# A change to a kernel

A Trainium2 kernel in raw Bass. Each change is traced through the code before it is run; then its result is given, and at the end why.

## The inputs

From the reference program:

~~~python
D_MODEL = 2048
BATCH = 1
SEQ = 256
DEPTH = 1
DEC_BATCH = 8
DEC_SEQ = 16
PAST_LEN = 256
CHUNK = 64
SWA_WIDTH = D_MODEL // 2
GLA_WIDTH = D_MODEL - SWA_WIDTH
SWA_HEAD_DIM = 64
SWA_HEADS = SWA_WIDTH // SWA_HEAD_DIM
SWA_KV_HEADS = max(1, SWA_HEADS // 8)
SWA_GROUP = SWA_HEADS // SWA_KV_HEADS
WINDOW = 128
WINDOW_CHUNKS = WINDOW // CHUNK
BAND = (WINDOW_CHUNKS + 1) * CHUNK
GLA_HEADS = 4
GLA_DV = GLA_WIDTH // GLA_HEADS
GLA_DK = GLA_DV // 2
GLA_GATE_RANK = 16
GLA_GATE_NORM = 16.0
GLA_BLOCK = 16
N_GROUPS = 4
EXPERTS_PER_GROUP = 8
N_EXPERTS = N_GROUPS * EXPERTS_PER_GROUP
TOP_K = 2
EXPERT_HIDDEN = D_MODEL // 4
MOE_BLOCK = 128
N_MOD = 6
EPS = 1e-6
NEG_INF = -1e30
IN_SIZES = (SWA_HEADS * SWA_HEAD_DIM, SWA_KV_HEADS * SWA_HEAD_DIM, SWA_KV_HEADS * SWA_HEAD_DIM,
            GLA_HEADS * GLA_DK, GLA_HEADS * GLA_DK, GLA_HEADS * GLA_DV, GLA_HEADS * GLA_DV,
            GLA_GATE_RANK)
D_IN = sum(IN_SIZES)
~~~

The reference program's inputs, by name, type and shape:

~~~text
x_prompt: float32 [1, 256, 2048]
x_sample: float32 [8, 16, 2048]
cache_swa_k: float32 [1, 8, 128, 2, 64]
cache_swa_v: float32 [1, 8, 128, 2, 64]
state_gla: float32 [1, 8, 4, 128, 256]
c_prompt: float32 [1, 2048]
c_sample: float32 [8, 2048]
g_mix_norm: float32 [1, 2048]
g_ffn_norm: float32 [1, 2048]
w_ada: float32 [1, 2048, 12288]
b_ada: float32 [1, 12288]
w_in: float32 [1, 2048, 4368]
attn_sinks: float32 [1, 16]
w_gla_gate: float32 [1, 16, 512]
b_gla_gate: float32 [1, 512]
g_gla_norm: float32 [1, 256]
w_out: float32 [1, 2048, 2048]
w_router_group: float32 [1, 2048, 4]
b_router_group: float32 [1, 4]
w_router_expert: float32 [1, 2048, 32]
b_router_expert: float32 [1, 32]
w_expert_gate: float32 [1, 32, 2048, 512]
w_expert_up: float32 [1, 32, 2048, 512]
w_expert_down: float32 [1, 32, 512, 2048]
g_final: float32 [2048]
~~~

## The kernel

This version passes the check below. Parts that the changes do not touch are left out, as marked.

~~~python
from contextlib import ExitStack
import concourse.bass as bass
from concourse import mybir
from concourse.alu_op_type import AluOpType as ALU
ACT = mybir.ActivationFunctionType
AX = mybir.AxisListType
F32 = mybir.dt.float32
I32 = mybir.dt.int32
U32 = mybir.dt.uint32
P = 128
D = 2048
KC = D // P
NT = 3
TOK = NT * P
NMOD = 6
DEC_B, DEC_T = 8, 16
# ... lines 17 to 23 left out
QN = 512
EPS = 1e-6
BIG = 4096.0
NEG = -1e30
# ... lines 28 to 39 stand in the diff
    if not isinstance(n, int) or n > 0:
        eng.wait_ge(sem, n)
# ... lines 42 to 51 left out
class Chain:
    def __init__(self, eng, sem):
        self.eng, self.sem, self.n, self.extra, self.at = eng, sem, 0, 0, 0
    def __call__(self, ins):
        ins.then_inc(self.sem, 1)
        self.n += 1
        self.eng.wait_ge(self.sem, self.extra + self.n)
    def count(self, ins):
        ins.then_inc(self.sem, 1)
        self.n += 1
    def wait(self):
        self.eng.wait_ge(self.sem, self.extra + self.n)
    def loop_from_one(self, per):
        self.n -= per
    def enter(self, i, per):
        self.at, self.per, self.extra = self.n, per, i * per
    def leave(self, times):
        assert self.n - self.at == self.per, (self.n - self.at, self.per)
        self.n, self.extra = self.at + times * self.per, 0
def encoder_step(nc, A, O):
    with ExitStack() as ctx:
        def sb(name, shape, dt=F32):
            return ctx.enter_context(nc.sbuf_tensor(name, shape, dt))
        def sem(name):
            return ctx.enter_context(nc.semaphore(name))
        ring = sb("ring", [P, RING * D])
        xbuf = sb("xbuf", [P, NT * D])
        hbuf = sb("hbuf", [P, KC * TOK])
        zbuf = sb("zbuf", [P, 16 * TOK])
        dbuf = sb("dbuf", [P, 2 * D])
        kva = sb("kva", [P, NT, 256])
        modr = sb("modr", [P, NMOD, QN])
        low = sb("low", [P, 1024])
        abT = low[:, 0:TOK]
# ... lines 86 to 89 left out
        ident = sb("ident", [P, P])
# ... lines 91 to 111 left out
        bank = [ctx.enter_context(nc.psum_tensor(f"bank{i}", [P, QN], F32)) for i in range(8)]
# ... lines 113 to 115 left out
        def unit(s):
            return ring[:, s * D:(s + 1) * D]
        def unit_pair(s):
            return ring[:, s * D:(s + 2) * D]
        arena = ring[:, PRE * D:RING * D]
        x = xbuf[:, :].rearrange("p (t d) -> p t d", t=NT)
        vr = xbuf[:, :].rearrange("p (a t c) -> p a t c", a=2, t=NT)
        hT = hbuf[:, :].rearrange("p (k n) -> p k n", k=KC)
# ... lines 124 to 131 stand in the diff
        empty = arena[:, 7200:7297].bitcast(I32)
        tri_le = arena[:, 6144:6272]
        after = arena[:, 6272:6400]
        tri_gts = arena[:, 6400:6528]
# ... lines 136 to 146 left out
        PT = dbuf[:, 3072:4096].rearrange("p (u n) -> p u n", u=2)
# ... lines 148 to 155 left out
        qdm = arena[:, 2048:3072].rearrange("p (u h n) -> p u h n", u=2, h=GH)
        kks = [arena[:, 3072:3584], kk]
        levels = modr[:, 0, :]
        until, causal = modr[:, 1, 0:128], modr[:, 1, 128:256]
# ... lines 160 to 166 stand in the diff
        br = kflat[:, 576:612]
        tab_a = hbuf[:, 5120:5152].bitcast(I32)
        tab_f = hbuf[:, 5152:5248].rearrange("p (q e) -> p q e", q=3)
        gbc = dbuf[:, :].rearrange("p (q c) -> p q c", q=2)
        mul_tmp = zbuf[:, 0:1536].rearrange("p (u c) -> p u c", u=NT)
# ... lines 172 to 182 left out
        gfin = hbuf[:, 2048:4096]
# ... lines 184 to 191 stand in the diff
        mods, modT_ps, modT_sb = sem("mods"), sem("modT_ps"), sem("modT_sb")
        h_prompt, h_sample = sem("h_prompt"), sem("h_sample")
        ev_a, ev_v = sem("ev_a"), sem("ev_v")
# ... lines 195 to 203 left out
        s_st = [sem("s_st0"), sem("s_st1")]
        kv_ps, s_new, inter, sp_out = sem("kv_ps"), sem("s_new"), sem("inter"), sem("sp_out")
        osq, r_exp, og_sb, ogT_ps, ogT_sb = sem("osq"), sem("r_exp"), sem("og_sb"), sem("ogT_ps"), sem("ogT_sb")
        gbc_ps, gbc_sb = sem("gbc_ps"), sem("gbc_sb")
        x_in2, x1, x1sq, x1sum = sem("x_in2"), sem("x1"), sem("x1sq"), sem("x1sum")
# ... lines 209 to 227 left out
        ada_v = w_ada.rearrange("(k p) (m c) -> p k m c", p=P, m=NMOD)
        in_v = w_in.rearrange("(k p) c -> p k c", p=P)
        out_v = w_out.rearrange("(k p) c -> p k c", p=P)
# ... lines 231 to 246 left out
        def o_bank(t, h):
# ... lines 248 to 312 stand in the diff
                    sp.dma_start(unit_pair(j), half_v.rearrange("p e f -> p (e f)")).then_inc(loaded[j], 16)
            expert(0, True)
            with sp.Fori(1, NE) as e:
                expert(e, False)
            sp.wait_ge(ov_rdy, 1)
            n_over = sp.value_load(ov_i[0:1, 0:1], min_val=0, max_val=NOVER)
            with sp.If(n_over > 0):
                with sp.Fori(0, n_over) as i:
                    e = sp.value_load(ov_i[0:1, bass.ds(i + 1, 1)], min_val=0, max_val=NE - 1)
                    for j in range(0, UE, 2):
                        sp.wait_ge(unit_used, U_MOE + UE * (NE - 1) + UE * i + j + 2)
# ... lines 324 to 328 left out
        def _(pool):
# ... lines 330 to 378 left out
            g.iota(token[:, :, :], [[TOK, 2], [P, NT]], base=0, channel_multiplier=1, allow_small_or_imprecise_dtypes=True)
            link(g.iota(tok_i[:, :], [[TOK, 2], [P, NT]], base=0, channel_multiplier=1))
            link(g.memset(half[0:64, :], 0.0))
            link(g.memset(half[64:128, :], 1.0))
# ... lines 383 to 395 stand in the diff
            g.dma_start(wgate[16:17, :], A["b_gla_gate"]).then_inc(small_in, 16)
            g.dma_start(gheadb[:, :], A["g_gla_norm"].broadcast_to([P, DV])).then_inc(small_in, 16)
            g.dma_start(sinkb[:, :], A["attn_sinks"].broadcast_to([P, SWA_H])).then_inc(small_in, 16)
            sk = A["attn_sinks"].rearrange("a (j h u) -> u h a j", j=SWA_KV, u=2)
            for u in range(2):
                for h in range(4):
                    r = 64 * u + 16 * h
                    g.dma_start(sinks_s[r:r + 16, :], sk[u, h].broadcast_to([16, SWA_KV]),
                                allow_slow_non_contiguous=True).then_inc(small_in, 16)
# ... lines 405 to 410 left out
            def pairs(m, w):
# ... lines 412 to 418 left out
                link(g.affine_select(out=right, in_=right, compare_op=ALU.is_ge, fill=0.0, base=w,
# ... lines 420 to 426 stand in the diff
            for m, value in ((until, 1.0 / 16.0), (causal, 1.0)):
# ... lines 428 to 433 left out
            pool.wait_ge(ev_a, 1)
            pool.wait_ge(ev_v, 1)
            for name, c in (("swa_k", 0), ("swa_v", 128)):
# ... lines 437 to 443 stand in the diff
            g.dma_start(wr[:, :, GRP:], A["w_router_expert"][0].rearrange("(k p) c -> p k c", p=P)).then_inc(router_in, 16)
            g.dma_start(br[:, 0:GRP], A["b_router_group"].broadcast_to([P, GRP])).then_inc(router_in, 16)
# ... lines 446 to 452 stand in the diff
            pool.wait_ge(s_new, 2)
            g.dma_start(O["gla_state_prompt"][0, 0].rearrange("h k v -> k h v"),
                        state.rearrange("p (h v) -> p h v", h=GH)).then_inc(sp_out, 16)
            for u in range(2):
                pool.wait_ge(s_new, 2 * u + 4)
                for q in range(4):
                    g.dma_start(so_v[2 * q + u], Sin[u][:, q, :].rearrange("p (h v) -> p h v", h=GH)).then_inc(s_st[u], 16)
            pool.wait_ge(og_sb, NT)
            for t in range(2):
                g.dma_start(x[:, t, :], A["x_prompt"][0, t * P:(t + 1) * P, :]).then_inc(x_in2, 16)
# ... lines 463 to 541 left out
        def _(pe):
            mm, tr = nc.tensor.matmul, nc.tensor.transpose
            pe.wait_ge(ident_ready, 1)
            pe.wait_ge(c_in, 32)
            for k in range(KC):
# ... lines 547 to 640 stand in the diff
            for q in range(4):
# ... lines 642 to 704 left out
            for s in range(24 + 3):
                if s < 24:
                    scores(s)
                if 0 <= s - 2 < 24:
# ... lines 709 to 716 stand in the diff
            pe.wait_ge(small_in, 16 * 15)
            pe.wait_ge(o_sb, 24)
            def gate_logits(t):
                mm(bank[5 + t][:, :], abT[:, t * P:(t + 1) * P], wgate, start=True, stop=True).then_inc(lg_ps, 1)
# ... lines 721 to 798 left out
            def mixed_T(t):
                pe.wait_ge(og_sb, t + 1)
                for c in range(8):
# ... lines 802 to 808 stand in the diff
            decays(0)
# ... lines 810 to 830 left out
            def spread(m, banks, before):
                for kind in range(2):
                    for q in range(4):
                        if kind:
                            pe.wait_ge(gbc_sb, before + q + 1)
                        r = slice(32 * q, 32 * q + 32)
# ... lines 837 to 860 stand in the diff
                if n == 1:
                    pe.wait_ge(x1, 5)
# ... lines 863 to 867 left out
                mm(bank[b + 1][:, :], sel[r, n // 4, :], modr[r, 3, :], start=True, stop=True).then_inc(bc_ps, 1)
# ... lines 869 to 905 left out
            pe.wait_ge(gbc_sb, 16)
            def rows_T(u, e, gat_need):
                pe.wait_ge(gat[u], gat_need)
                rows = xg[u].rearrange("p (n c) -> p c n", c=8)
                for c in range(8):
                    last = tr(bank[c // 4][:, (c % 4) * P:(c % 4 + 1) * P], rows[:, c, :], ident[:, :])
# ... lines 912 to 918 stand in the diff
                for j in range(8):
                    expert_landed(j, e)
                    w = unit(j).rearrange("p (k f) -> p k f", k=4)
# ... lines 922 to 927 left out
                    last.then_inc(unit_used, 1)
# ... lines 929 to 966 left out
        def _(act):
# ... lines 968 to 970 left out
            def inv_rms(sq, n_done, cols, out, n):
                act.wait_ge(sq, n_done)
                af(rs[:, 0, out], stat[:, cols], ACT.Ln, scale=1.0 / n, bias=stat[:, 45:46]).then_inc(rlog, 1)
# ... lines 974 to 977 left out
            rcount = [0]
# ... lines 979 to 985 stand in the diff
                    act.wait_ge(xsq, t)
                af(hbuf[:, 0:D], x[:, t, :], ACT.Square, accum_out=stat[:, t:t + 1]).then_inc(xsq, 1)
            inv_rms(xsq, 3, slice(0, NT), slice(0, NT), D)
# ... lines 989 to 1008 stand in the diff
                    act.wait_ge(silu_sb, 1)
                af(r_tmp[t % 2], vr[:, 1, t, :], ACT.Exp, scale=-1.0).then_inc(r_exp, 1)
            for i in range(4):
                act.wait_ge(unit_used, U_V + 4 * i + 4)
                for c in range(2):
                    o = 1024 * c + QN * (i % 2)
# ... lines 1015 to 1023 stand in the diff
            act.wait_ge(kT_ps, 1)
# ... lines 1025 to 1027 left out
            for s in range(24 + 3):
# ... lines 1029 to 1036 left out
                if 0 <= s - 2 < 24:
# ... lines 1038 to 1041 left out
                    src, dst = bank[4 + r % 2], PT[:, r % 2, :]
# ... lines 1043 to 1050 left out
                if 0 <= s - 3 < 24:
                    r = s - 3
                    act.wait_ge(o_ps, r + 1)
                    src = bank[6][:, 0:P]
# ... lines 1055 to 1186 left out
        def _(dve):
            link = Chain(dve, ch_v)
            v = nc.vector
            ts, tt, stt, cp = v.tensor_scalar, v.tensor_tensor, v.scalar_tensor_tensor, v.tensor_copy
# ... lines 1191 to 1193 left out
            def refine(done, cols, out, n):
                y, m, w = (rs[:, q, out] for q in range(3))
                dve.wait_ge(rstd, done)
                link_(ts(m, stat[:, cols], 1.0 / n, EPS, ALU.mult, ALU.add))
                link_(tt(w, y, y, ALU.mult))
                link_(tt(w, w, m, ALU.mult))
# ... lines 1200 to 1248 stand in the diff
                s_ = r_tmp[t % 2]
                link(ts(s_, s_, 1.0, None, ALU.add))
# ... lines 1251 to 1253 left out
                tt(r4, r4, gheadb[:, :].unsqueeze(1).broadcast_to([P, GH, DV]), ALU.mult).then_inc(silu_sb, 1)
            for i in range(4):
                dve.wait_ge(unit_used, U_V + 4 * i + 4)
# ... lines 1257 to 1264 stand in the diff
                    for t in range(NT):
                        silu_gain(t)
            dve.wait_ge(ev_a, 1)
# ... lines 1268 to 1274 stand in the diff
            dve.wait_ge(kT_ps, 1)
            for j in range(SWA_KV):
                last = cp(kT2[:, j, :], bank[j][:, 0:TOK])
# ... lines 1278 to 1280 left out
            dve.wait_ge(small_in, 16 * 15)
# ... lines 1282 to 1305 left out
            def soft_b(s):
# ... lines 1307 to 1311 left out
                for u in range(2):
# ... lines 1313 to 1329 stand in the diff
                stt(lg[:, t, :], bank[5 + t][:, :], 0.0, lg[:, t, :], ALU.min, ALU.subtract).then_inc(lg_sb, 1)
            def decayed(t):
                q3, k3 = zT[:, 8:12, t * P:(t + 1) * P], zT[:, 12:16, t * P:(t + 1) * P]
# ... lines 1333 to 1419 left out
            dve.wait_ge(s_in[1], 64)
# ... lines 1421 to 1443 stand in the diff
            for s, (n, t, q) in enumerate(H2_STEPS):
# ... lines 1445 to 1567 left out
                    y_copy(0, i + NE, 16 * 16 + 16 * i)
# ... lines 1569 to 1575 stand in the diff
                if t < 2:
                    dve.nop().then_inc(fin_rs, 1)
                    return
                stt(x[:, t, :], x[:, t, :], rs[:, 0, t:t + 1], gfin, ALU.mult, ALU.mult).then_inc(fin_rdy, 1)
# ... lines 1580 to 1612 left out
~~~

## The check

Each version is built for the chip and then run in the instruction-level simulator with its race detector on. The run must end, and the outputs must be finite and agree with the reference within bounds. A version can fail by a data race, a semaphore race, a deadlock, NaN or inf, wrong values, a read of memory that it has not written, or a refusal by the build. The simulator fills memory that was never written with NaN and refuses most reads of bytes that still belong to an earlier tile.

## Change 1, to the kernel above

~~~diff
--- before.py
+++ after.py
@@ -28,12 +28,10 @@
 COL_KV, COL_QB, COL_VB, COL_AB = 1024, 1280, 2304, 4352
 PRE = 8
 RING = 12
-U_ADA0 = 0
-U_KVA = 2 * KC
-U_T = U_KVA + 3
-U_V = U_T + 48
-U_ADA4 = U_V + 16
-U_OUT = U_ADA4 + 32
+U_AB = 8
+U_T = U_AB + 1
+U_V = U_T + 12
+U_OUT = U_V + 16
 U_MOE = U_OUT + 16
 UE = 12
 def wait_count(eng, sem, n):
@@ -124,8 +122,9 @@
         zT = zbuf[:, :].rearrange("p (k n) -> p k n", k=16)
         crow = zbuf[0:9, 0:D]
         ctmp = dbuf[:, 2560:2704].rearrange("p (k r) -> p k r", k=KC)
-        bias = arena[:, 0:2048].rearrange("p (m c) -> p m c", m=4)
-        mix_gain = arena[:, 3072:3584]
+        brow = zbuf[0:48, 2048:2176]
+        bcol = arena[:, 7600:7648]
+        pick = arena[:, 7648:7657]
         ffn_gain = arena[:, 5120:5632]
         modT = arena[:, 7300:7588].rearrange("p (m k r) -> p m k r", m=2, k=KC)
         cT = dbuf[:, 2048:2560].rearrange("p (k r) -> p k r", k=KC)
@@ -160,7 +159,7 @@
         state = zbuf[:, 0:1024]
         pre = zbuf[:, 1024:1536].rearrange("p (h n) -> p h n", h=GH)
         Sin = [dbuf[:, :].rearrange("p (q c) -> p q c", q=4),
-               ring[:, D:3 * D].rearrange("p (q c) -> p q c", q=4)]
+               ring[:, 5 * D:7 * D].rearrange("p (q c) -> p q c", q=4)]
         r_tmp = [arena[:, 1024 * u:1024 * u + 1024] for u in range(2)]
         kflat = kva[:, :, :].rearrange("p t c -> p (t c)")
         wr = kflat[:, 0:576].rearrange("p (k c) -> p k c", k=KC)
@@ -184,8 +183,11 @@
         yk = [ring[:, 4096 * t:4096 * t + 4096].rearrange("p (k d) -> p k d", k=2) for t in range(NT)]
         sqf = ring[:, 12288:14336]
         loaded = [sem(f"loaded{s}") for s in range(RING)]
-        unit_used = sem("unit_used")
-        x_in, c_in, small_in, cache_in, bias_in = (sem(n) for n in ("x_in", "c_in", "small_in", "cache_in", "bias_in"))
+        unit_used, ada_used = sem("unit_used"), sem("ada_used")
+        x_in = [sem("x_in0"), sem("x_in1"), sem("x_in_s")]
+        c_in, small_in, cache_in, bias_in = (sem(n) for n in ("c_in", "small_in", "cache_in", "bias_in"))
+        pick_sb, mod_t = sem("pick_sb"), sem("mod_t")
+        brow_in, brow_ps, bcol_sb, part_sb, ab_sb = (sem(n) for n in ("brow_in", "brow_ps", "bcol_sb", "part_sb", "ab_sb"))
         ident_ready, gate_zero, consts = sem("ident_ready"), sem("gate_zero"), sem("consts")
         c_exp, cT_ps, cT_sb = sem("c_exp"), sem("cT_ps"), sem("cT_sb")
         xsq, xn, xT_ps, xT_sb = sem("xsq"), sem("xn"), sem("xT_ps"), sem("xT_sb")
@@ -248,65 +250,76 @@
             if t == 2:
                 return bank[GO_BANKS[h]][:, 0:DV]
             return bank[5 + h // 2][:, (h % 2) * DV:(h % 2 + 1) * DV]
-        def loads_before(s):
-            return len(range(s, U_MOE, PRE)) if s < PRE else 0
+        loads = [0] * RING
+        landing = {}
+        def w_slot(n):
+            return n % 4
+        def a_slot(n):
+            return 4 + n % 4
         block = ctx.enter_context(nc.Block())
         @block.sync
         def _(sp):
             sp.dma_start(crow[0:1, :], A["c_prompt"]).then_inc(c_in, 16)
             sp.dma_start(crow[1:9, :], A["c_sample"]).then_inc(c_in, 16)
             for t in range(2):
-                sp.dma_start(x[:, t, :], A["x_prompt"][0, t * P:(t + 1) * P, :]).then_inc(x_in, 16)
-            sp.dma_start(x[:, 2, :], A["x_sample"].rearrange("b t d -> (b t) d")).then_inc(x_in, 16)
-            def fetch(n, src, dst=None, shift=0):
-                if n >= PRE:
-                    sp.wait_ge(unit_used, n - PRE + 1 + shift)
-                dst = unit(n % PRE) if dst is None else dst
-                sp.dma_start(dst, src).then_inc(loaded[n % PRE], 16)
+                sp.dma_start(x[:, t, :], A["x_prompt"][0, t * P:(t + 1) * P, :]).then_inc(x_in[t], 16)
+            sp.dma_start(x[:, 2, :], A["x_sample"].rearrange("b t d -> (b t) d")).then_inc(x_in[2], 16)
+            sp.dma_start(brow[0:32, :], A["b_ada"][0, 0:2 * D].rearrange("(k c) -> k c", c=P)).then_inc(brow_in, 16)
+            sp.dma_start(brow[32:48, :], A["g_mix_norm"][0].rearrange("(k c) -> k c", c=P)).then_inc(brow_in, 16)
             def quad(s):
                 return unit(s).rearrange("p (k c) -> p k c", k=4)
-            for m in range(2):
-                for k in range(KC):
-                    fetch(U_ADA0 + m * KC + k, ada_v[:, k, m, :])
-            for q in range(2):
-                n = U_KVA + q
-                fetch(n, in_v[:, 8 * q:8 * q + 8, COL_KV:COL_KV + 256],
-                      unit(n % PRE).rearrange("p (k c) -> p k c", k=8))
-            n = U_KVA + 2
-            fetch(n, in_v[:, :, COL_AB:COL_AB + 16], unit(n % PRE)[:, 0:256].rearrange("p (k c) -> p k c", k=KC))
-            with sp.Fori(0, 2) as a:
-                n = U_T
-                for b in range(2):
-                    for q in range(4):
-                        fetch(n, in_v[:, 4 * q:4 * q + 4, bass.ds(a * COL_QB + QN * b, QN)], quad(n % PRE), 24 * a)
-                        n += 1
-                    for k in range(8 * b, 8 * b + 8):
-                        fetch(n, ada_v[:, k, bass.ds(a + 2, 1), :].rearrange("p m c -> p (m c)"), None, 24 * a)
-                        n += 1
-            for i in range(4):
-                for q in range(4):
-                    n = U_V + 4 * i + q
-                    c = COL_VB + QN * ((i + 2) % 4)
-                    fetch(n, in_v[:, 4 * q:4 * q + 4, c:c + QN], quad(n % PRE))
-            for m in range(2):
-                for k in range(KC):
-                    fetch(U_ADA4 + m * KC + k, ada_v[:, k, 4 + m, :])
-            for i in range(4):
-                for q in range(4):
-                    n = U_OUT + 4 * i + q
-                    if n == U_OUT + 6:
-                        sp.wait_ge(s_st[1], 64)
-                    fetch(n, out_v[:, 4 * q:4 * q + 4, QN * i:QN * i + QN], quad(n % PRE))
+            def fetch_w(n, src, dst=None):
+                if n >= 4:
+                    sp.wait_ge(unit_used, n - 3)
+                slot = w_slot(n)
+                sp.dma_start(unit(slot) if dst is None else dst, src).then_inc(loaded[slot], 16)
+                loads[slot] += 1
+                landing["w", n] = 16 * loads[slot]
+            def fetch_a(n, src, dst=None):
+                if n >= 4:
+                    sp.wait_ge(ada_used, n - 3)
+                slot = a_slot(n)
+                sp.dma_start(unit(slot) if dst is None else dst, src).then_inc(loaded[slot], 16)
+                loads[slot] += 1
+                landing["a", n] = 16 * loads[slot]
+            def fetch_row(n):
+                m, k = 2 + (n - 32) // KC, n % KC
+                fetch_a(n, ada_v[:, k, m, :])
+            for g in range(4):
+                for j in range(8):
+                    m, u = j // 4, j % 4
+                    n = 8 * g + j
+                    fetch_a(n, ada_v[:, 4 * u:4 * u + 4, m, QN * g:QN * g + QN], quad(a_slot(n)))
+                fetch_w(2 * g, in_v[:, 4 * g:4 * g + 4, 0:QN], quad(w_slot(2 * g)))
+                n = 2 * g + 1
+                fetch_w(n, in_v[:, 4 * g:4 * g + 4, COL_KV:COL_KV + 256],
+                        unit(w_slot(n))[:, 0:1024].rearrange("p (k c) -> p k c", k=4))
+            fetch_w(U_AB, in_v[:, :, COL_AB:COL_AB + 16], unit(w_slot(U_AB))[:, 0:256].rearrange("p (k c) -> p k c", k=KC))
+            for i in range(12):
+                n, c = U_T + i, (QN, COL_QB, COL_QB + QN)[i // 4]
+                fetch_w(n, in_v[:, 4 * (i % 4):4 * (i % 4) + 4, c:c + QN], quad(w_slot(n)))
+                for a in range(32 + 32 * i // 12, 32 + 32 * (i + 1) // 12):
+                    fetch_row(a)
+            for i in range(16):
+                n, c = U_V + i, COL_VB + QN * ((i // 4 + 2) % 4)
+                fetch_w(n, in_v[:, 4 * (i % 4):4 * (i % 4) + 4, c:c + QN], quad(w_slot(n)))
+            for a in range(64, 96):
+                fetch_row(a)
+            for i in range(16):
+                n, c = U_OUT + i, QN * (i // 4)
+                fetch_w(n, out_v[:, 4 * (i % 4):4 * (i % 4) + 4, c:c + QN], quad(w_slot(n)))
             def expert(e, first):
                 for j in range(0, UE, 2):
                     if first:
-                        if j < PRE:
-                            last = max(n for n in range(U_MOE) if n % PRE in (j, j + 1))
-                            sp.wait_ge(unit_used, last + 1)
+                        if j < 4:
+                            sp.wait_ge(unit_used, U_MOE - 2 + j)
+                        elif j == 4:
+                            sp.wait_ge(ada_used, 96)
+                            sp.wait_ge(s_st[1], 64)
                         elif j == PRE:
                             sp.wait_ge(og_sb, NT)
                             sp.wait_ge(s_new, 6)
-                            sp.wait_ge(mods, NMOD + 2)
+                            sp.wait_ge(mods, 5)
                     else:
                         sp.wait_ge(unit_used, U_MOE + UE * (e - 1) + j + 2)
                     half_v = (eg_v, eu_v, ed_v)[j // 4][:, bass.ds(e, 1), j % 4 // 2, :]
@@ -383,13 +396,10 @@
             link(g.memset(empty[:, :], int(BIG)))
             g.memset(par_tmp[:, 0, 0:1], 0.0).then_inc(consts, 1)
             bv = A["b_ada"][0].rearrange("(m g c) -> g m c", m=NMOD, g=4)
-            gm = A["g_mix_norm"].rearrange("a (g c) -> g a c", g=4)
             gf = A["g_ffn_norm"].rearrange("a (g c) -> g a c", g=4)
             for q in range(4):
                 r = slice(32 * q, 32 * q + 32)
-                g.dma_start(bias[r, :, :], bv[q:q + 1, 0:4].broadcast_to([32, 4, QN])).then_inc(bias_in, 16)
-                g.dma_start(modr[r, 4:6, :], bv[q:q + 1, 4:6].broadcast_to([32, 2, QN])).then_inc(bias_in, 16)
-                g.dma_start(mix_gain[r].unsqueeze(1), gm[q:q + 1].broadcast_to([32, 1, QN])).then_inc(bias_in, 16)
+                g.dma_start(modr[r, 2:6, :], bv[q:q + 1, 2:6].broadcast_to([32, 4, QN])).then_inc(bias_in, 16)
             pool.wait_ge(gate_zero, 1)
             for q in range(4):
                 g.dma_start(wgate[32 * q:32 * q + 16, :], A["w_gla_gate"][0]).then_inc(small_in, 16)
@@ -420,7 +430,7 @@
                                      pattern=[[2 * w, n], [1, w]], channel_multiplier=-1))
                 link(g.affine_select(out=right, in_=right, compare_op=ALU.is_ge, fill=0.0, base=-w,
                                      pattern=[[-2 * w, n], [0, w]], channel_multiplier=1))
-            pool.wait_ge(modT_ps, 2)
+            pool.wait_ge(modT_ps, 8)
             blocks(levels[:, 0:P], False, 1.0 / 16.0)
             for l, w in enumerate((16, 32, 64)):
                 pairs(levels[:, (l + 1) * P:(l + 2) * P], w)
@@ -437,7 +447,6 @@
                 g.dma_start(O[name + "_prompt"][0, 0].rearrange("w j c -> w (j c)"), kva[:, 1, c:c + 128]).then_inc(kv_out, 16)
                 g.dma_start(O[name + "_sample"][0].rearrange("b t j c -> (b t) (j c)"), kva[:, 2, c:c + 128]).then_inc(kv_out, 16)
             pool.wait_ge(kv_out, 64)
-            pool.wait_ge(mods, 3)
             g.dma_start(v_new[:, :, :], O["swa_v_sample"][0].rearrange("b t j c -> t b (j c)")).then_inc(vnew_in, 16)
             pool.wait_ge(o_sb, 24)
             g.dma_start(wr[:, :, 0:GRP], A["w_router_group"][0].rearrange("(k p) c -> p k c", p=P)).then_inc(router_in, 16)
@@ -446,7 +455,7 @@
             g.dma_start(br[:, GRP:], A["b_router_expert"].broadcast_to([P, NE])).then_inc(router_in, 16)
             for q in range(4):
                 g.dma_start(ffn_gain[32 * q:32 * q + 32].unsqueeze(1), gf[q:q + 1].broadcast_to([32, 1, QN])).then_inc(router_in, 16)
-            pool.wait_ge(mods, 7)
+            pool.wait_ge(mods, 4)
             for u in range(2):
                 for q in range(4):
                     g.dma_start(Sin[u][:, q, :].rearrange("p (h v) -> p h v", h=GH), st_v[2 * q + u]).then_inc(s_in[u], 16)
@@ -547,94 +556,117 @@
                 last = tr(bank[5][:, 9 * k:9 * k + 9], crow[:, k * P:(k + 1) * P], ident[0:9, 0:9])
             last.then_inc(cT_ps, 1)
             pe.wait_ge(cT_sb, 1)
+            pe.wait_ge(brow_in, 32)
+            tr(bank[6][:, 128:176], brow, ident[0:48, 0:48]).then_inc(brow_ps, 1)
             def x_T(n):
                 t, q = n // 4, n % 4
                 pe.wait_ge(xn, t + 1)
-                if n >= 2:
-                    pe.wait_ge(xT_sb, n - 1)
+                if n >= 4:
+                    pe.wait_ge(xT_sb, n - 3)
                 for k in range(4):
-                    last = tr(bank[6 + n % 2][:, k * P:(k + 1) * P], x[:, t, (4 * q + k) * P:(4 * q + k + 1) * P], ident[:, :])
+                    last = tr(bank[n % 4][:, k * P:(k + 1) * P], x[:, t, (4 * q + k) * P:(4 * q + k + 1) * P], ident[:, :])
                 last.then_inc(xT_ps, 1)
-            def landed(n, extra=0):
-                pe.wait_ge(loaded[n % PRE], 16 * (n // PRE + 1) + extra)
-            def ada(b, n, k, extra=0):
-                landed(n, extra)
+            def landed_w(n):
+                pe.wait_ge(loaded[w_slot(n)], landing["w", n])
+                return unit(w_slot(n))
+            def landed_a(n):
+                pe.wait_ge(loaded[a_slot(n)], landing["a", n])
+                return unit(a_slot(n))
+            def ada_quarter(g, j):
+                m, u = j // 4, j % 4
+                w = landed_a(8 * g + j).rearrange("p (k c) -> p k c", k=4)
+                if u == 0 and g + m:
+                    pe.wait_ge(part_sb, 2 * g + m)
                 for q in range(4):
-                    last = mm(bank[b][32 * q:32 * q + 32, :], cT[:, k, :], unit(n % PRE)[:, q * QN:(q + 1) * QN],
+                    last = mm(bank[7][32 * q:32 * q + 32, :], cT[:, 4 * u + q, :], w[:, q, :], start=(u == 0), stop=(u == 3))
+                last.then_inc(ada_used, 1)
+            def columns(g, m):
+                pe.wait_ge(part_sb, 2 * g + m + 1)
+                pe.wait_ge(bcol_sb, 1)
+                if g + m:
+                    pe.wait_ge(modT_sb, 2 * g + m)
+                for c in range(4):
+                    last = mm(bank[6][:, 36 * m + 9 * c:36 * m + 9 * c + 9], modr[:, m, c * P:(c + 1) * P], pick, start=True, stop=True)
+                last.then_inc(modT_ps, 1)
+            def dense(g, p):
+                k = 4 * g + p // 2
+                wq = landed_w(2 * g).rearrange("p (k c) -> p k c", k=4)
+                wk = landed_w(2 * g + 1)[:, 0:1024].rearrange("p (k c) -> p k c", k=4)
+                pe.wait_ge(h_prompt, k + 1)
+                pe.wait_ge(h_sample, 2 * g + 2)
+                for c in (2, 3) if p % 2 else (0, 1):
+                    last = mm(bank[c][:, 0:TOK], wq[:, k % 4, c * P:(c + 1) * P], hT[:, k, :], start=(k == 0), stop=(k == KC - 1))
+                if p == 7:
+                    last.then_inc(unit_used, 1)
+                for t in (1, 2) if p % 2 else (0,):
+                    last = mm(bank[4 + t // 2][:, 256 * (t % 2):256 * (t % 2) + 256], hT[:, k, t * P:(t + 1) * P], wk[:, k % 4, :],
+                              start=(k == 0 and t != 1), stop=(k == KC - 1), skip_group_check=True)
+                if p == 7:
+                    last.then_inc(unit_used, 1)
+            def ada(b, n):
+                w, k = landed_a(n), n % KC
+                for q in range(4):
+                    last = mm(bank[b][32 * q:32 * q + 32, :], cT[:, k, :], w[:, q * QN:(q + 1) * QN],
                               start=(k == 0), stop=(k == KC - 1))
-                last.then_inc(unit_used, 1)
-            for m in range(2):
-                for k in range(KC):
-                    n = m * KC + k
-                    ada(4 + m, n, k)
-                    if n >= 8 and n % 2 == 0:
-                        x_T((n - 8) // 2)
-            for m in range(2):
-                pe.wait_ge(mods, 1 + 2 * m)
-                if m == 0:
-                    pe.wait_ge(xT_sb, 12)
-                for c in range(4):
-                    last = tr(bank[6 + m][:, c * P:(c + 1) * P], modr[:, m, c * P:(c + 1) * P], ident[:, :])
-                last.then_inc(modT_ps, 1)
-            def h_chunk(k):
-                pe.wait_ge(h_prompt, k + 1)
-                pe.wait_ge(h_sample, 2 * (k // 4) + 2)
-            for q in range(2):
-                n = U_KVA + q
-                landed(n)
-                w = unit(n % PRE).rearrange("p (k c) -> p k c", k=8)
-                for kk_ in range(8):
-                    k = 8 * q + kk_
-                    h_chunk(k)
-                    for t in range(NT):
-                        last = mm(bank[t][:, 0:256], hT[:, k, t * P:(t + 1) * P], w[:, kk_, :],
+                last.then_inc(ada_used, 1)
+            pe.wait_ge(pick_sb, 1)
+            for j in range(8):
+                ada_quarter(0, j)
+                if j >= 4:
+                    for n in range(3 * (j - 4), 3 * (j - 4) + 3):
+                        x_T(n)
+                if j == 5:
+                    columns(0, 0)
+            for g in range(1, 6):
+                for j in range(8):
+                    if 3 <= j and g <= 4:
+                        dense(g - 1, j - 3)
+                    elif j < 3 and g >= 2:
+                        dense(g - 2, j + 5)
+                    if g < 4:
+                        ada_quarter(g, j)
+                    if j == 1 and g <= 4:
+                        columns(g - 1, 1)
+                    if j == 5 and g < 4:
+                        columns(g, 0)
+            pe.wait_ge(modT_sb, 8)
+            w = landed_w(U_AB)[:, 0:256].rearrange("p (k c) -> p k c", k=KC)
+            for k in range(KC):
+                r = 32 * (k % 4)
+                last = mm(bank[6][r:r + 16, 0:TOK], w[:, k, :], hT[:, k, :], start=(k < 4), stop=(k >= KC - 4))
+            last.then_inc(unit_used, 1)
+            for i in range(12):
+                if i % 4 == 0:
+                    pe.wait_ge(ev_a, i // 4 + 1)
+                    pe.wait_ge(ev_v, i // 4 + 1)
+                w = landed_w(U_T + i).rearrange("p (k c) -> p k c", k=4)
+                for kk_ in range(4):
+                    k = 4 * (i % 4) + kk_
+                    for c in range(4):
+                        last = mm(bank[c][:, 0:TOK], w[:, kk_, c * P:(c + 1) * P], hT[:, k, :],
                                   start=(k == 0), stop=(k == KC - 1))
                 last.then_inc(unit_used, 1)
-            n = U_KVA + 2
-            landed(n)
-            w = unit(n % PRE)[:, 0:256].rearrange("p (k c) -> p k c", k=KC)
-            for k in range(KC):
-                r = 32 * (k % 4)
-                last = mm(bank[3][r:r + 16, 0:TOK], w[:, k, :], hT[:, k, :], start=(k < 4), stop=(k >= KC - 4))
-            last.then_inc(unit_used, 1)
-            def block_T(n, extra):
-                for q in range(4):
-                    landed(n + q, extra)
-                    w = unit((n + q) % PRE).rearrange("p (k c) -> p k c", k=4)
-                    for kk_ in range(4):
-                        k = 4 * q + kk_
-                        for c in range(4):
-                            last = mm(bank[c][:, 0:TOK], w[:, kk_, c * P:(c + 1) * P], hT[:, k, :],
-                                      start=(k == 0), stop=(k == KC - 1))
-                    last.then_inc(unit_used, 1)
-            def block_V(n, extra):
-                for q in range(4):
-                    landed(n + q, extra)
-                    w = unit((n + q) % PRE).rearrange("p (k c) -> p k c", k=4)
-                    for kk_ in range(4):
-                        k = 4 * q + kk_
-                        for t in range(NT):
-                            last = mm(bank[t][:, :], hT[:, k, t * P:(t + 1) * P], w[:, kk_, :],
-                                      start=(k == 0), stop=(k == KC - 1))
-                    last.then_inc(unit_used, 1)
-            with pe.Fori(0, 2) as a:
-                for b in range(2):
-                    pe.wait_ge(ev_a, 2 * a + (1 + b))
-                    pe.wait_ge(ev_v, 2 * a + (1 + b))
-                    block_T(U_T + 12 * b, 48 * a)
-                    if b == 0:
-                        pe.wait_ge(mods, a + 3)
-                    for k in range(8 * b, 8 * b + 8):
-                        ada(4, U_T + 4 + 4 * b + k, k, 48 * a)
-            for i in range(4):
-                pe.wait_ge(ev_a, 5 + i)
-                pe.wait_ge(ev_v, 5 + i)
-                block_V(U_V + 4 * i, 0)
+                for a in range(32 + 32 * i // 12, 32 + 32 * (i + 1) // 12):
+                    if a == 32 + KC:
+                        pe.wait_ge(mods, 1)
+                    ada(7, a)
+            for i in range(16):
+                if i % 4 == 0:
+                    pe.wait_ge(ev_a, i // 4 + 4)
+                    pe.wait_ge(ev_v, i // 4 + 4)
+                w = landed_w(U_V + i).rearrange("p (k c) -> p k c", k=4)
+                for kk_ in range(4):
+                    k = 4 * (i % 4) + kk_
+                    for t in range(NT):
+                        last = mm(bank[t][:, :], hT[:, k, t * P:(t + 1) * P], w[:, kk_, :],
+                                  start=(k == 0), stop=(k == KC - 1))
+                last.then_inc(unit_used, 1)
             pe.wait_ge(kdup_sb, 1)
             pe.wait_ge(cache_in, 80)
-            pe.wait_ge(mods, 5)
-            pe.wait_ge(ev_a, 9)
-            pe.wait_ge(ev_v, 9)
+            pe.wait_ge(mods, 2)
+            pe.wait_ge(ab_sb, 1)
+            pe.wait_ge(ev_a, 8)
+            pe.wait_ge(ev_v, 8)
             for j in range(SWA_KV):
                 for t in range(NT):
                     last = tr(bank[j][:, t * P:(t + 1) * P], kdup[:, t, j, :, :].rearrange("p u c -> p (u c)"), ident[:, :])
@@ -709,8 +741,8 @@
                     probs_T(s - 2)
                 for n in range(min(32 * s // 26, 32), min(32 * (s + 1) // 26, 32)):
                     if n == KC:
-                        pe.wait_ge(mods, 6)
-                    ada(7, U_ADA4 + n, n % KC)
+                        pe.wait_ge(mods, 3)
+                    ada(7, 64 + n)
                 if 0 <= s - 3 < 24:
                     values(s - 3)
             pe.wait_ge(consts, 1)
@@ -802,7 +834,7 @@
                     last = tr(bank[5 + c // 4][:, (c % 4) * P:(c % 4 + 1) * P], vr[:, 0, t % 2, c * P:(c + 1) * P], ident[:, :])
                     if c % 4 == 3:
                         last.then_inc(ogT_ps, 1)
-            pe.wait_ge(mods, 7)
+            pe.wait_ge(mods, 4)
             for t in range(NT):
                 gate_logits(t)
             pe.wait_ge(gla_consts, 1)
@@ -837,24 +869,21 @@
                         mm(bank[banks[q]][:, :], sel[r, kind, :], modr[r, m, :], start=True, stop=True).then_inc(gbc_ps, 1)
             pe.wait_ge(ogT_sb, 2 * NT)
             spread(2, GATE_BANKS[0], 0)
-            with pe.Fori(0, 2) as a:
-                for b in range(2):
-                    for q in range(4):
-                        n = U_OUT + 4 * b + q
-                        landed(n, 16 * a)
-                        w = unit(n % PRE).rearrange("p (k c) -> p k c", k=4)
-                        if q == 0:
-                            pe.wait_ge(x1, a + 1 if b == 0 else 2 * a + 1)
-                            if b:
-                                pe.wait_ge(gbc_sb, 8)
-                        for kk_ in range(4):
-                            k = 4 * q + kk_
-                            for t in range(NT):
-                                last = mm(bank[3 * b + t][:, :], hT[:, k, t * P:(t + 1) * P], w[:, kk_, :],
-                                          start=(k == 0), stop=(k == KC - 1))
-                        last.then_inc(unit_used, 1)
+            for i in range(16):
+                w = landed_w(U_OUT + i).rearrange("p (k c) -> p k c", k=4)
+                b = i // 4
+                if i % 4 == 0:
+                    pe.wait_ge(x1, max(b, 1))
+                    if b == 1:
+                        pe.wait_ge(gbc_sb, 8)
+                for kk_ in range(4):
+                    k = 4 * (i % 4) + kk_
+                    for t in range(NT):
+                        last = mm(bank[3 * (b % 2) + t][:, :], hT[:, k, t * P:(t + 1) * P], w[:, kk_, :],
+                                  start=(k == 0), stop=(k == KC - 1))
+                last.then_inc(unit_used, 1)
             pe.wait_ge(router_in, 128)
-            pe.wait_ge(mods, NMOD + 2)
+            pe.wait_ge(mods, 5)
             def spread_norm(n):
                 if n == 0:
                     pe.wait_ge(gbc_sb, 8)
@@ -912,7 +941,7 @@
                 last.then_inc(eT_ps, 1)
             def expert_landed(j, e):
                 j -= j % 2
-                pe.wait_ge(loaded[j], 16 * loads_before(j) + 16 + e * 16)
+                pe.wait_ge(loaded[j], 16 * loads[j] + 16 + e * 16)
             def up(u, e, t_need):
                 pe.wait_ge(eT_v, t_need)
                 pe.wait_ge(eT_a, t_need)
@@ -979,7 +1008,7 @@
             act.wait_ge(cT_ps, 1)
             af(ctmp.rearrange("p k r -> p (k r)"), bank[5][:, 0:9 * KC], ACT.Exp, scale=-1.0).then_inc(c_exp, 1)
             for t in range(NT):
-                act.wait_ge(x_in, 48)
+                act.wait_ge(x_in[t], 16)
                 if t == 0:
                     act.wait_ge(ident_ready, 1)
                 if t:
@@ -989,20 +1018,21 @@
             for n in range(12):
                 t, q = n // 4, n % 4
                 act.wait_ge(xT_ps, n + 1)
-                cp(hT[:, 4 * q:4 * q + 4, t * P:(t + 1) * P], bank[6 + n % 2][:, :].rearrange("p (k c) -> p k c", k=4)).then_inc(xT_sb, 1)
-            act.wait_ge(modT_sb, 2)
+                cp(hT[:, 4 * q:4 * q + 4, t * P:(t + 1) * P], bank[n % 4][:, :].rearrange("p (k c) -> p k c", k=4)).then_inc(xT_sb, 1)
             act.wait_ge(xT_sb, 12)
             for k in range(KC):
+                if k % 4 == 0:
+                    act.wait_ge(modT_sb, k // 2 + 2)
                 af(hT[:, k, 0:2 * P], hT[:, k, 0:2 * P], ACT.Identity, scale=modT[:, 1, k, 0:1], bias=modT[:, 0, k, 0:1]).then_inc(h_prompt, 1)
-            act.wait_ge(unit_used, U_KVA + 3)
-            cp(kva[:, 0, :], bank[0][:, 0:256])
-            cp(kva[:, 1, :], bank[1][:, 0:256]).then_inc(ev_a, 1)
-            with act.Fori(0, 2) as a:
-                for b in range(2):
-                    act.wait_ge(unit_used, 24 * a + (U_T + 12 * b + 4))
-                    for c in range(2):
-                        last = cp(zT[:, bass.ds(8 * a + (4 * b + c), 1), :].rearrange("p a n -> p (a n)"), bank[c][:, 0:TOK])
-                    last.then_inc(ev_a, 1)
+            act.wait_ge(unit_used, U_AB)
+            for c in range(2):
+                cp(zT[:, c, :], bank[c][:, 0:TOK])
+            cp(kva[:, 0:2, :].rearrange("p t c -> p (t c)"), bank[4][:, :]).then_inc(ev_a, 1)
+            for i in range(1, 4):
+                act.wait_ge(unit_used, U_T + 4 * i)
+                for c in range(2):
+                    last = cp(zT[:, 4 * i + c, :], bank[c][:, 0:TOK])
+                last.then_inc(ev_a, 1)
             vflat = xbuf[:, :].rearrange("p (a c) -> p a c", a=2)
             def sigmoid_exp(t):
                 if t == 2:
@@ -1015,9 +1045,8 @@
                     last = cp(vflat[:, 1 - i // 2, o:o + QN], bank[c][:, :])
                 last.then_inc(ev_a, 1)
                 if i == 1:
-                    act.wait_ge(mods, 5)
-                    act.wait_ge(ev_a, 7)
-                    act.wait_ge(ev_v, 7)
+                    act.wait_ge(ev_a, 6)
+                    act.wait_ge(ev_v, 6)
                     for t in range(NT):
                         sigmoid_exp(t)
             act.wait_ge(silu_sb, NT)
@@ -1200,49 +1229,65 @@
                 link_(ts(w, w, -0.5, 1.5, ALU.mult, ALU.add))
                 link_(tt(y, y, w, ALU.mult))
             link_ = Chain(dve, ch_r)
+            dve.wait_ge(ident_ready, 1)
+            for q in range(4):
+                last = cp(pick[32 * q:32 * q + 32, :], ident[32 * q:32 * q + 32, 32 * q:32 * q + 9])
+            last.then_inc(pick_sb, 1)
             dve.wait_ge(c_exp, 1)
             link(ts(ctmp, ctmp, 1.0, None, ALU.add))
             link(v.reciprocal(ctmp, ctmp))
             tt(cT[:, :, 0:9], bank[5][:, 0:9 * KC].rearrange("p (k r) -> p k r", k=KC), ctmp, ALU.mult).then_inc(cT_sb, 1)
+            dve.wait_ge(brow_ps, 1)
+            cp(bcol[:, 0:16], bank[6][:, 128:144])
+            ts(bcol[:, 16:32], bank[6][:, 144:160], 1.0, None, ALU.add)
+            cp(bcol[:, 32:48], bank[6][:, 160:176]).then_inc(bcol_sb, 1)
             refine(1, slice(0, NT), slice(0, NT), D)
             for t in range(NT):
                 ts(x[:, t, :], x[:, t, :], rs[:, 0, t:t + 1], None, ALU.mult).then_inc(xn, 1)
             dve.wait_ge(consts, 1)
-            dve.wait_ge(bias_in, 16 * 12)
-            dve.wait_ge(unit_used, KC)
-            tt(modr[:, 0, :], bank[4][:, :], bias[:, 0, :], ALU.add).then_inc(mods, 1)
-            dve.wait_ge(unit_used, 2 * KC)
-            tt(modr[:, 1, :], bank[5][:, :], bias[:, 1, :], ALU.add).then_inc(mods, 1)
-            dve.wait_ge(mods, 2)
-            stt(modr[:, 1, :], modr[:, 1, :], 1.0, mix_gain, ALU.add, ALU.mult).then_inc(mods, 1)
-            for m in range(2):
-                dve.wait_ge(modT_ps, m + 1)
-                src = bank[6 + m][:, :].rearrange("p (c g r) -> p g c r", c=4, g=4)[:, :, :, 0:9]
-                cp(modT[:, m, :, :].rearrange("p (g c) r -> p g c r", g=4), src).then_inc(modT_sb, 1)
-            dve.wait_ge(modT_sb, 2)
-            dve.wait_ge(xT_sb, 12)
-            for q in range(4):
-                hs = hT[:, 4 * q:4 * q + 4, 256:384].rearrange("p k (b n) -> p k b n", b=DEC_B)
+            last_mod = Chain(dve, mod_t)
+            for g in range(4):
+                for m in range(2):
+                    dve.wait_ge(ada_used, 8 * g + 4 * m + 4)
+                    cp(modr[:, m, :], bank[7][:, :]).then_inc(part_sb, 1)
+                    dve.wait_ge(modT_ps, 2 * g + m + 1)
+                    src = bank[6][:, 36 * m:36 * m + 36].rearrange("p (c r) -> p c r", r=9)
+                    out = modT[:, m, 4 * g:4 * g + 4, :]
+                    c0 = 16 * m + 4 * g
+                    if m == 0:
+                        tt(out, src, bcol[:, c0:c0 + 4].unsqueeze(2).broadcast_to([P, 4, 9]), ALU.add).then_inc(modT_sb, 1)
+                    else:
+                        last_mod(tt(out, src, bcol[:, c0:c0 + 4].unsqueeze(2).broadcast_to([P, 4, 9]), ALU.add))
+                        tt(out, out, bcol[:, 32 + 4 * g:36 + 4 * g].unsqueeze(2).broadcast_to([P, 4, 9]), ALU.mult).then_inc(modT_sb, 1)
+                dve.wait_ge(modT_sb, 2 * g + 2)
+                dve.wait_ge(xT_sb, 12)
+                hs = hT[:, 4 * g:4 * g + 4, 256:384].rearrange("p k (b n) -> p k b n", b=DEC_B)
                 for m, op in ((1, ALU.mult), (0, ALU.add)):
-                    c = modT[:, m, 4 * q:4 * q + 4, 1:9].unsqueeze(3).broadcast_to([P, 4, DEC_B, DEC_T])
+                    c = modT[:, m, 4 * g:4 * g + 4, 1:9].unsqueeze(3).broadcast_to([P, 4, DEC_B, DEC_T])
                     tt(hs, hs, c, op).then_inc(h_sample, 1)
                     if m == 1:
-                        dve.wait_ge(h_sample, 2 * q + 1)
-            dve.wait_ge(unit_used, U_KVA + 3)
-            cp(kva[:, 2, :], bank[2][:, 0:256])
+                        dve.wait_ge(h_sample, 2 * g + 1)
+            dve.wait_ge(unit_used, U_AB)
+            cp(kva[:, 2, :], bank[5][:, 0:256])
+            for c in range(2, 4):
+                last = cp(zT[:, c, :], bank[c][:, 0:TOK])
+            last.then_inc(ev_v, 1)
+            dve.wait_ge(unit_used, U_AB + 1)
             for q in range(4):
-                last = cp(abT[32 * q:32 * q + 16, :], bank[3][32 * q:32 * q + 16, 0:TOK])
-            last.then_inc(ev_v, 1)
-            with dve.Fori(0, 2) as a:
-                for b in range(2):
-                    dve.wait_ge(unit_used, 24 * a + (U_T + 12 * b + 4))
-                    for c in range(2, 4):
-                        last = cp(zT[:, bass.ds(8 * a + (4 * b + c), 1), :].rearrange("p a n -> p (a n)"), bank[c][:, 0:TOK])
-                    last.then_inc(ev_v, 1)
-                dve.wait_ge(unit_used, 24 * a + (U_T + 24))
-                m = bass.ds(a + 2, 1)
-                tt(modr[:, m, :].rearrange("p m c -> p (m c)"), bank[4][:, :],
-                   bias[:, m, :].rearrange("p m c -> p (m c)"), ALU.add).then_inc(mods, 1)
+                last = cp(abT[32 * q:32 * q + 16, :], bank[6][32 * q:32 * q + 16, 0:TOK])
+            last.then_inc(ab_sb, 1)
+            def row_mod(m, b):
+                dve.wait_ge(ada_used, 16 * (m + 1))
+                dve.wait_ge(bias_in, 64)
+                tt(modr[:, m, :], bank[b][:, :], modr[:, m, :], ALU.add).then_inc(mods, 1)
+            for i in range(1, 4):
+                if i == 3:
+                    row_mod(2, 7)
+                dve.wait_ge(unit_used, U_T + 4 * i)
+                for c in range(2, 4):
+                    last = cp(zT[:, 4 * i + c, :], bank[c][:, 0:TOK])
+                last.then_inc(ev_v, 1)
+            row_mod(3, 7)
             vflat = xbuf[:, :].rearrange("p (a c) -> p a c", a=2)
             def silu_gain(t):
                 dve.wait_ge(r_exp, t + 1)
@@ -1257,8 +1302,8 @@
                 o = 2048 + QN * (i % 2)
                 cp(vflat[:, 1 - i // 2, o:o + QN], bank[2][:, :]).then_inc(ev_v, 1)
                 if i == 0:
-                    dve.wait_ge(ev_a, 5)
-                    dve.wait_ge(ev_v, 5)
+                    dve.wait_ge(ev_a, 4)
+                    dve.wait_ge(ev_v, 4)
                     link(ts(zT[:, 8:12, :], zT[:, 8:12, :], DK ** -0.5, None, ALU.mult))
                 if i == 1:
                     dve.wait_ge(small_in, 16 * 15)
@@ -1268,7 +1313,6 @@
             for u in range(2):
                 last = cp(kdup[:, :, :, u, :], kva[:, :, 0:128].rearrange("p t (j c) -> p t j c", j=SWA_KV))
             last.then_inc(kdup_sb, 1)
-            dve.wait_ge(unit_used, U_ADA4)
             for j in range(SWA_KV):
                 for b in range(DEC_B):
                     cp(q_s[:, b, j, :].rearrange("p (h n) -> p h n", h=4), zT[:, 4 * j:4 * j + 4, 256 + 16 * b:272 + 16 * b])
@@ -1313,17 +1357,14 @@
                     p = sS[s % 3][:, u * n:(u + 1) * n]
                     last = ts(p, p, st[:, 4 + u:5 + u], None, ALU.mult)
                 last.then_inc(p_sb, 1)
-            def late_mod(m):
-                dve.wait_ge(unit_used, U_ADA4 + KC * (m - 3))
-                tt(modr[:, m, :], bank[7][:, :], modr[:, m, :], ALU.add).then_inc(mods, 1)
             for s in range(25):
                 if s == 13:
-                    late_mod(4)
+                    row_mod(4, 7)
                 if s < 24:
                     soft_a(s)
                 if s:
                     soft_b(s - 1)
-            late_mod(5)
+            row_mod(5, 7)
             dve.wait_ge(o_sb, 24)
             def log_sigmoid(t):
                 dve.wait_ge(lg_ln, t + 1)
@@ -1421,23 +1462,19 @@
             for n in range(1, 4):
                 sample_states(n)
             dve.wait_ge(router_in, 128)
-            dve.wait_ge(mods, NMOD + 1)
+            dve.wait_ge(mods, 4)
             stt(modr[:, 4, :], modr[:, 4, :], 1.0, ffn_gain, ALU.add, ALU.mult).then_inc(mods, 1)
             dve.wait_ge(gbc_sb, 8)
             dve.wait_ge(x_in2, 48)
             dve.nop().then_inc(x1, 1)
-            with dve.Fori(0, 2) as a:
-                link.enter(a, 6)
-                for b in range(2):
-                    dve.wait_ge(unit_used, 8 * a + (U_OUT + 4 * b + 4))
-                    dve.wait_ge(x1, 2 * a + (b + 1))
-                    for t in range(NT):
-                        g_ = gbc[:, t // 2, bass.ds(1024 * a + QN * b, QN)]
-                        xs = x[:, t, bass.ds(1024 * a + QN * b, QN)]
-                        link(tt(mul_tmp[:, t, :], bank[3 * b + t][:, :], g_, ALU.mult))
-                        last = tt(xs, xs, mul_tmp[:, t, :], ALU.add)
-                    last.then_inc(x1, 1)
-                link.leave(2)
+            for b in range(4):
+                dve.wait_ge(unit_used, U_OUT + 4 * b + 4)
+                dve.wait_ge(x1, b + 1)
+                for t in range(NT):
+                    xs = x[:, t, QN * b:QN * b + QN]
+                    link(tt(mul_tmp[:, t, :], bank[3 * (b % 2) + t][:, :], gbc[:, t // 2, QN * b:QN * b + QN], ALU.mult))
+                    last = tt(xs, xs, mul_tmp[:, t, :], ALU.add)
+                last.then_inc(x1, 1)
             dve.wait_ge(x1sq, 4 * NT)
             v.tensor_reduce(stat[:, 0:NT], x1_parts, AX.X, ALU.add).then_inc(x1sum, 1)
             refine(5, slice(0, NT), slice(0, NT), D)
@@ -1569,7 +1606,7 @@
             with dve.Else():
                 dve.nop()
             fin = Chain(dve, ev_v)
-            fin.n = 9
+            fin.n = 8
             dve.wait_ge(gfin_in, 16)
             def normed(t):
                 refine(t + 6, slice(t, t + 1), slice(t, t + 1), D)
~~~

### Trace

1. The diff, hunk by hunk.
- Constants: `U_AB = 8`, `U_T = 9`, `U_V = 21`, `U_OUT = 37`, and `U_MOE = U_OUT + 16 = 53`.
- Views: `bias` and `mix_gain` go; `brow` (zbuf), `bcol` and `pick` (arena 7600:7657) arrive; `Sin[1]` moves to ring slots 5 and 6.
- Semaphores: `ada_used`, `x_in[3]`, `pick_sb`, `mod_t`, `brow_in`, `brow_ps`, `bcol_sb`, `part_sb` and `ab_sb` are new.
- SP: weights use slots `n % 4` and ada units use `4 + n % 4`, with new waits for expert 0.
- Pool: `bias_in` becomes 4 DMAs; the waits on `modT_ps` and `mods` are renumbered, and one is removed.
- PE: `ada_quarter`, `columns` and `dense` are interleaved; banks 0-3 take `x_T`, 4/5 take kv, 6 takes columns and ab, 7 takes ada. T and OUT loops are unrolled.
- ACT and DVE: matching evacuations, with `ev_*` totalling 8 and `mods` totalling 5.

2. Bias columns. PE transposes `brow` [48,128] into `bank[6][:, 128:176]` after `brow_in` 32. DVE adds 1.0 to columns 16:32 and keeps the gain in 32:48. The result `(out + bias + 1) * gain` equals the old formula. `last_mod` waits between the two DVE operations on `out`. DVE's own read of `bcol` follows `modT_ps`, which PE gives only after `bcol_sb`. The values and their order hold.

3. Do the quadrant partials sum correctly? Quadrant q accumulates k = 4u+q over u = 0..3, and `pick` has ones at (32q+i, i) for i < 9. The matmul of `modr` with `pick` sums the four quadrants. Bank 7 is restarted only after `part_sb` 2g+m: (0,1) waits 1, (1,0) waits 2, (3,1) waits 7. Bank 6 is rewritten only after `modT_sb` 2g+m. The matmul at `U_AB` waits `modT_sb` 8. These orders are complete.

4. Bank 4 holds two groups. At k=0, t=0 starts and clears the bank's bits; t=1 has start false and overwrites, as the Trainium skill's PSUM page allows for disjoint columns with one `first_mm`. t=2 starts bank 5, whose earlier cT contents DVE read before `cT_sb`. No later start at k > 0 disturbs either group.

5. Could the head deadlock? In group 1, PE does `columns(0,1)` at j=1 and `dense(0,0)` at j=3. The latter needs `h_prompt` 1 and `h_sample` 2, which need `modT_sb` 2 and `xT_sb` 12; all twelve `x_T` are issued in group 0. SP's a15 waits `ada_used` 12, which sits behind `dense(0,0)`, but w0 and w1 were issued after a7. a23 waits 20, behind `dense(1,0)`, and w2 and w3 are already issued. a31 waits 28, behind `dense(2,0)`, and w4, w5 are issued. w4 waits `unit_used` 1, given by `dense(0,7)` at g=2, j=2. w6 waits 3, given at g=3, j=2. The head progresses.

6. Middle and tail of the streams. For T, i=1: SP fetches w10 (waits 7), then a34..36 (waits 31, 32, 33); PE gives 33 at `ada(7, 32)` in i=0. PE interleaves by the same ranges. `ev_a` runs 1, then 2..4 for T, then 5..8 for V; PE waits 1..3, 4..7 and finally 8. DVE runs the same totals. `mods` gives m=2:1, m=3:2, m=4:3, m=5:4, gain:5, matching the waits 1, 2, 3, 4, 5.

7. Removed waits. DVE's `wait_ge(unit_used, U_ADA4)` meant 16 units after U_V, and the V loop's last trip already waits `U_V + 16`. ACT's `mods` 5 before `r_tmp` protected `bias`, which is gone. Pool's `mods` 3 stood before the load of `v_new`, whose address is left out, so nothing is claimed about it. Other arena tenants near 7600 are also in omitted lines.

8. `Sin[1]` in slots 5 and 6: Pool loads it after `mods` 4, which follows `ada_used` 96, so all ada reads are complete. Expert 0 at j=4 waits `ada_used` 96 and `s_st[1]` 64. Slots 4..7 are covered.

9. Weight slots within the stream: `fetch_w(n)` waits `unit_used` n-3, which says unit n-4, the former tenant of slot n%4, has been consumed. At n=52 it waits 49, so unit 48 is done. At n=37 it waits 34. This rule is right for every n.

10. Handover to the experts. The old code computed the last unit in either slot of the pair: `last = max(n ... if n % PRE in (j, j + 1))`, then waited `last + 1`. The new code is:
`if j < 4: sp.wait_ge(unit_used, U_MOE - 2 + j)`.
With U_MOE = 53, the last units are 49 in slot 49%4=1, 50 in slot 2, 51 in slot 3 and 52 in slot 52%4=0.
- j=2 loads slots 2 and 3 and waits 53, which exceeds the needed 52.
- j=0 loads slots 0 and 1 and waits 51. Slot 1 needs 50, but slot 0 holds unit 52 and needs 53.

The formula would suit a U_MOE divisible by 4; the extra `U_AB` unit makes it 53.

11. Does anything else order that access? SP issues unit 52's load into slot 0 after `unit_used` 49, then the loads finish, then expert 0's `unit_pair(0)` after `unit_used` 51. That count is given when PE finishes unit 50. PE waits for unit 52's landing only at i=15 of the output loop, after unit 51, and then reads `unit(0)`. The waits on `og_sb`, `s_new` and `mods` come only at j=8. So the expert DMA's write to slot 0 is ordered neither after PE's 48 matmuls... more exactly 12 matmuls (4 kk by 3 t) on unit 52, nor after the DMA that fills unit 52. The Trainium skill's DMA page states that two DMAs on one queue are not ordered in completion, so the issue order on SP does not help.

12. Side effect: both DMAs increment `loaded[0]`. PE waits `landing["w", 52]` = 16*14 = 224, while the expert load takes it to 240. The expert's partial increments could help meet 224, a semaphore hazard with the same cause. The overlapping memory access is present on every schedule the detector considers, since no edge exists.

13. The remaining counts: `expert_landed` uses `loads[j]`, 14 for slot 0, 13 for slot 2, 24 for slots 4 and 6, and 0 for slot 8, so the values are consistent. The output loop's x1 waits 1, 1, 2, 3 keep the alternating banks safe.

14. Weighing: the reordered head, bank sharing and counts hold as far as the printed lines show. The j=0 wait of 51 leaves slot 0 unprotected while unit 52 is still to be read. The forecast is a data race on ring slot 0, between expert 0's first load and output-projection unit 52; the shared `loaded[0]` count ranks second.

Verdict before the run: it fails with a data race (chance of passing: 5 in 100).

### Result

The version deadlocked.

~~~text
DeadlockException: Deadlock detected!
simulate(): machine quiescent with 15 timeline(s) still parked — deadlock:
  Core 0: DVE waits for PE, PE waits for DVE.
  The program has branches, so an instruction said to be still to come may never run.
  Core 0: DVE is stuck at I-4707 (TensorCopy, kernel.py:1288): unit_used (Sem112) is 16 and must be >= 17. PE I-1701 (Matmult, kerne
~~~

## Trying a fix

The message has DVE at `unit_used` 16, needing 17; its PE part is cut. In the T loop, 17 is `U_T + 4 * i` at i=2. PE reaches 16 after unit `U_T + 6`. Its i=6 range is 48 to 49, and at `a == 32 + KC` it waits `mods` 1. The change puts `row_mod(2, 7)`, which gives that count, under `if i == 3`, behind the wait for 17: a cycle. It must precede that wait, yet follow the i=1 evacuation that PE needs at i=4. Dropping PE's wait would let `ada(7, 48)` overwrite unread bank 7. Independently, steps 10 and 11 hold: unit 52 in slot 0 needs `unit_used` 53, so the expert handover is mended too.

~~~diff
--- before.py
+++ after.py
@@ -313,5 +313,5 @@
                     if first:
                         if j < 4:
-                            sp.wait_ge(unit_used, U_MOE - 2 + j)
+                            sp.wait_ge(unit_used, U_MOE)
                         elif j == 4:
                             sp.wait_ge(ada_used, 96)
@@ -1282,5 +1282,5 @@
                 tt(modr[:, m, :], bank[b][:, :], modr[:, m, :], ALU.add).then_inc(mods, 1)
             for i in range(1, 4):
-                if i == 3:
+                if i == 2:
                     row_mod(2, 7)
                 dve.wait_ge(unit_used, U_T + 4 * i)
~~~

At i=2 DVE has already given `ev_v` 2, so PE can finish `ada(7, 47)` at i=5 and raise `ada_used` to 48. DVE then gives `mods` 1 and PE moves on to 17. The handover wait of 53 depends only on loads already issued, so it adds no cycle. Later counts keep their totals. The remaining risk is a hidden overlap in left-out addresses, notably `v_new` after its removed wait. Chance of passing: 77 in 100.

The patched version passed the check.

The pass bears out both patched places together; the patched version was not run on a chip. The second hunk, which moves `row_mod(2, 7)` to i=2, cures the cycle. The handover hunk, the first, was not tested alone, as the failing run stopped earlier. At j=2 the wait was already 53, so only j=0 changes, to the count slot 0 needs. Nothing of the change is given up. "depends only on loads already issued" is false: unit 52 also waits for `x1` 3 from DVE.

## Why change 1 failed

By the code, each engine meets its waits in program order, so an increment placed behind a wait cannot help to satisfy it. Before the change, both DVE's wait and its `mods` increment followed the PE work they needed, in the same trip. For the ring, a slot may be refilled only after its last reader's count. On a chip the cyclic waits would never be met, a hang by the code's arithmetic (not run).

The trace in hindsight. Step 6 went wrong. It noted that "PE interleaves by the same ranges" and that "`mods` gives m=2:1 ... matching the waits", which compares totals and never places an increment beside the wait it must precede. Setting `if a == 32 + KC` against `if i == 3`, trip by trip, would have shown the cycle. Step 14's "reordered head, bank sharing and counts hold" therefore overstated what was checked.

Steps 10 and 11 named another fault that the code bears out. It lies behind the deadlock, so the failing run did not reach it. The patched version waits for `U_MOE` there. What the checker would have said of that fault alone was not run.

To carry over. When two engines' loops are unrolled and interleaved by a rounding formula, find the trip in which each guarded wait falls and check that the other engine's increment does not sit behind a count that only a later trip gives. Matching totals do not show this.
